# A change to a kernel

A Trainium2 kernel in Tile. Each change is traced through the code before it is run; then its result is given, and at the end why.

## The inputs

From the reference program:

~~~python
D_MODEL = 1024
BATCH = 1
SEQ = 256
DEPTH = 1
GRID_W = 64
CTX_LEN = 256
NH_M = 4
DQK_M = D_MODEL // 8
DV_M = D_MODEL // 4
MLSTM_CHUNK = 128
NH_D = 8
DH_D = D_MODEL // 16
Q_BLOCK = 128
ROPE_BASE = 10000.0
N_EXPERTS = 32
TOP_K = 4
D_FF = D_MODEL
SWIGLU_LIMIT = 7.0
SWIGLU_ALPHA = 1.702
EXPERT_BLOCK = 128
NORM_EPS = 1e-6
SPLIT_SIZES = (NH_M * DQK_M, NH_M * DQK_M, NH_M * DV_M, 4 * NH_M, NH_M * DV_M,
               NH_D * 2 * DH_D, NH_D * 2 * DH_D, NH_D * 2 * DH_D, D_MODEL, D_MODEL)
IN_COLS = sum(SPLIT_SIZES)
kernel_name = 'hybrid_mlstm_diffattn_moe_dit'
_drawn_inputs = setup_inputs
def setup_inputs(seed: int = 0) -> dict:
    key = jax.random.key(seed)
    ks = jax.random.split(key, 24)
    def nrm(k, shape, scale):
        return jax.random.normal(k, shape, jnp.float32) * scale
    L = DEPTH
    gate_base = jnp.array([0.0, 3.0, 0.0, 3.0], jnp.float32)[None, :, None]
    return {
        'x': nrm(ks[0], (BATCH, SEQ, D_MODEL), 1.0),
        'c': nrm(ks[1], (BATCH, D_MODEL), 1.0),
        'ctx': nrm(ks[2], (BATCH, CTX_LEN, D_MODEL), 1.0),
        'c_ctx': nrm(ks[3], (D_MODEL,), 1.0),
        'ada_w': nrm(ks[4], (L, D_MODEL, 6 * D_MODEL), 0.5 * D_MODEL ** -0.5),
        'ada_b': nrm(ks[5], (L, 6 * D_MODEL), 0.02),
        'norm1_g': 1.0 + nrm(ks[6], (L, D_MODEL), 0.02),
        'norm2_g': 1.0 + nrm(ks[7], (L, D_MODEL), 0.02),
        'w_in': nrm(ks[8], (L, D_MODEL, IN_COLS), D_MODEL ** -0.5),
        'mlstm_gate_b': (gate_base + nrm(ks[9], (L, 4, NH_M), 0.1)).reshape(L, 4 * NH_M),
        'mlstm_norm_g': 1.0 + nrm(ks[10], (L, NH_M, DV_M), 0.02),
        'diff_lambda': nrm(ks[11], (L, 4, DH_D), 0.1),
        'diff_norm_g': 1.0 + nrm(ks[12], (L, NH_D, 2 * DH_D), 0.02),
        'w_branch_a': nrm(ks[13], (L, NH_M * DV_M, D_MODEL), (NH_M * DV_M) ** -0.5),
        'w_branch_b': nrm(ks[14], (L, NH_D * 2 * DH_D, D_MODEL), (NH_D * 2 * DH_D) ** -0.5),
        'w_out': nrm(ks[15], (L, D_MODEL, D_MODEL), D_MODEL ** -0.5),
        'router_w': nrm(ks[16], (L, D_MODEL, N_EXPERTS), D_MODEL ** -0.5),
        'router_b': nrm(ks[17], (L, N_EXPERTS), 0.01),
        'exp_w1': nrm(ks[18], (L, N_EXPERTS, D_MODEL, 2 * D_FF), D_MODEL ** -0.5),
        'exp_b1': nrm(ks[19], (L, N_EXPERTS, 2 * D_FF), 0.01),
        'exp_w2': nrm(ks[20], (L, N_EXPERTS, D_FF, D_MODEL), D_FF ** -0.5),
        'exp_b2': nrm(ks[21], (L, N_EXPERTS, D_MODEL), 0.01),
        'final_norm_g': 1.0 + nrm(ks[22], (D_MODEL,), 0.02),
    }
def setup_inputs(seed=0):
    import zlib
    import numpy as np
    out = dict(_drawn_inputs(seed))
    spreads = {}
    factors = {'norm1_g': 4.405,
     'norm2_g': 2.976,
     'mlstm_norm_g': 8.0,
     'diff_lambda': 3.401,
     'diff_norm_g': 7.324,
     'router_b': 5.248,
     'exp_b1': 8.0,
     'exp_b2': 61.249,
     'final_norm_g': 8.2}
    for name, (base, spread) in spreads.items():
        noise = np.random.default_rng([zlib.crc32(name.encode()), seed]).standard_normal(out[name].shape)
        drawn = base * np.exp(spread * noise) if base else spread * noise
        out[name] = jnp.asarray(drawn.astype(out[name].dtype))
    for name, factor in factors.items():
        out[name] = (out[name] * factor).astype(out[name].dtype)
    return out
~~~

## The kernel

This version passes the check below. Parts that the changes do not touch are left out, as marked.

~~~python
from contextlib import ExitStack
import numpy as np
import concourse.bass as bass
import concourse.tile as tile
from concourse import mybir
from concourse.bass import ds
from concourse._compat import with_exitstack
F32 = mybir.dt.float32
F32R = mybir.dt.float32r
BF16 = mybir.dt.bfloat16
I32 = mybir.dt.int32
AF = mybir.ActivationFunctionType
OP = mybir.AluOpType
AX = mybir.AxisListType
PSUM = bass.MemoryType.PSUM
DRAM = bass.MemoryType.DRAM
D = 1024
KT = D // 128
T = 256
CTX = 256
E = 32
CAP = 64
EPS = 1e-6
LAM_INIT = 0.2
NEG = -1.0e30
R1, R2, LOOK = 4, 14, 2
PER_M, PER_D = 5, 5
FAR = 4096.0
HOMES = dict(xc=[0], wk=[1, 2], mk=[3], mv=[4, 5], sums=[6, 7], hm=[8], dk=[1, 3], dv=[2, 4], og=[0], ah=[6], al=[7],
             od=[5], tg=[8, 0], bh=[1], bl=[2], yh=[3], yl=[4], wo=[6, 7])
ORDER = (1, 2, 3, 9, 0, 0, 0, 0, 5, 6, 12, 4, 10, 11, 7, 8, 13, 14)
C_MQ, C_MK, C_MV, C_G, C_O, C_DQ, C_DK, C_DV, C_P8, C_P9 = (
    0, 512, 1024, 2048, 2064, 3088, 4112, 5136, 6160, 7184)
K_ID, K_TRI, K_IOTA, K_FOLD = 0, 128, 256, 320
K_N = 352
F_MF, F_MB, F_COS, F_SIN = 0, 256, 512, 768
F_N = 1024
SWAP16 = [(i + 16) % 32 for i in range(32)]
def const_blocks():
    c = np.zeros((128, K_N), np.float32)
    f = np.zeros((128, F_N), np.float32)
    p = np.arange(128)
    c[:, K_ID:K_ID + 128] = np.eye(128)
    c[:, K_TRI:K_TRI + 128] = p[:, None] < p[None, :]
    c[:, K_IOTA:K_IOTA + 64] = np.arange(64)
    c[:, K_FOLD:K_FOLD + 32] = p[:, None] % 32 == np.arange(32)
    allow = p[:, None] <= p[None, :]
    for b in range(2):
        f[:, F_MF + 128 * b:F_MF + 128 * b + 128] = np.where(allow, 0.0, NEG)
        f[:, F_MB + 128 * b:F_MB + 128 * b + 128] = np.where(allow.T, 0.0, NEG)
    t = np.arange(T)
    inv = np.float32(10000.0) ** (-np.arange(16, dtype=np.float32) / np.float32(16))
    row = (t // 64).astype(np.float32)
    col = (t % 64).astype(np.float32)
    for ch in range(128):
        ang = ((row if ch % 64 < 32 else col) * inv[ch % 16]).astype(np.float32)
        f[ch, F_COS:F_COS + 256] = np.cos(ang)
        f[ch, F_SIN:F_SIN + 256] = np.sin(ang) * (-1.0 if ch % 32 < 16 else 1.0)
    return c, f
class Work:
    def __init__(self):
        self.live = []
    def add(self, gen):
        self.live.append(gen)
        return gen
    def tick(self):
        for g in list(self.live):
            if next(g, self) is self:
                self.live.remove(g)
    def finish(self, name, named):
        while name not in named or named[name] in self.live:
            self.tick()
def pipe(units, period):
    units, live, t = list(units), [], 0
    while units or live:
        if units and t % period == 0:
            live.append(units.pop(0))
        for g in list(live):
            if next(g, pipe) is pipe:
                live.remove(g)
        t += 1
        yield
@with_exitstack
def hybrid_layer(ctx: ExitStack, tc, a, out, dbg=None):
    nc = tc.nc
    mm = nc.tensor.matmul
    tr = nc.tensor.transpose
    dve, act, pool = nc.vector, nc.scalar, nc.gpsimd
    ENG = mybir.EngineType
    ctx.enter_context(tc.manual_schedule())
    def dump(name, ap):
        if dbg and name in dbg:
            nc.gpsimd.dma_start(dbg[name], ap)
    def lanes(ap):
        return ap.bitcast(F32)
    def rsqrt(y, v, t):
        dve.tensor_scalar(y.bitcast(I32), v.bitcast(I32), -0.5, 1597463007.0, op0=OP.mult, op1=OP.add)
        dve.tensor_tensor(out=t, in0=y, in1=y, op=OP.mult)
        dve.tensor_tensor(out=t, in0=t, in1=v, op=OP.mult)
        dve.scalar_tensor_tensor(t, t, -10.0 / 3.0, t, op0=OP.add, op1=OP.mult)
        dve.scalar_tensor_tensor(y, t, 5.0, y, op0=OP.add, op1=OP.mult)
        dve.tensor_tensor(out=t, in0=y, in1=y, op=OP.mult)
        dve.scalar_tensor_tensor(t, t, -27.0 / 1024.0, v, op0=OP.mult, op1=OP.mult)
        dve.scalar_tensor_tensor(y, t, 0.5625, y, op0=OP.add, op1=OP.mult)
    def rstd_of(pool_, ssq, n, shape, name):
        v = pool_.tile(shape, F32, name=name + "v", bufs=1)
        y = pool_.tile(shape, F32, name=name + "y", bufs=1)
        t = pool_.tile(shape, F32, name=name + "t", bufs=1)
        dve.tensor_scalar(v, ssq, 1.0 / n, EPS, op0=OP.mult, op1=OP.add)
        rsqrt(y, v, t)
        return y
    def bcast(dst, src, off=0, n=D):
        nc.gpsimd.dma_start(dst, bass.AP(tensor=src.tensor, offset=src.offset + off, ap=[[0, 128], [1, n]]))
    keep = ctx.enter_context(tc.tile_pool(name="keep", bufs=1))
    ring = ctx.enter_context(tc.tile_pool(name="ring", bufs=R1))
    dram = ctx.enter_context(tc.tile_pool(name="dram", bufs=1, space=DRAM))
    def piece(src_ap, k, n, pool_=None, tile_=None):
        w = tile_ if tile_ is not None else (pool_ or ring).tile([128, 2048], F32, name="w", tag="w")
        v = w[:, 0:k * n].rearrange("p (k n) -> p k n", k=k)
        nc.sync.dma_start(v, src_ap)
        return v
    fr = ExitStack()
    early = ctx.enter_context(tc.tile_pool(name="early", bufs=1))
    four = fr.enter_context(tc.tile_pool(name="four", bufs=3))
    tmp2 = fr.enter_context(tc.tile_pool(name="tmp2", bufs=6))
    big = [fr.enter_context(tc.tile_pool(name="big%d" % i, bufs=1)) for i in range(9)]
    homes = {k: list(v) for k, v in HOMES.items()}
    stg = fr.enter_context(tc.tile_pool(name="stg", bufs=3))
    sm = fr.enter_context(tc.tile_pool(name="sm", bufs=1))
    upool = fr.enter_context(tc.tile_pool(name="upool", bufs=1))
    ps_acc = ctx.enter_context(tc.tile_pool(name="ps_acc", bufs=4, space=PSUM))
    ps_s = fr.enter_context(tc.tile_pool(name="ps_s", bufs=1, space=PSUM))
    ps_p = fr.enter_context(tc.tile_pool(name="ps_p", bufs=2, space=PSUM))
    def b8(shape, name, dtype=F32):
        return big[homes[name].pop(0)].tile(shape, dtype, name=name, tag="b8")
    def f4(shape, name):
        return four.tile(shape, F32, name=name, tag="f4")
    def t2(shape, name):
        return tmp2.tile(shape, F32, name=name, tag="t2")
    def acc():
        return ps_acc.tile([128, 512], F32, name="acc", tag="acc")
    def pp():
        return ps_p.tile([128, 512], F32, name="pp", tag="pp")
    cst = keep.tile([128, K_N], F32, name="cst")
    x1 = keep.tile([128, 2, D], F32, name="x1")
    u2 = keep.tile([128, 2, D], F32, name="u2")
    gate = keep.tile([128, 2, E], F32, name="gate")
    sel = keep.tile([128, 2, E], BF16, name="sel")
    posm = keep.tile([128, 2, E], F32, name="posm")
    cnt = keep.tile([1, 1], I32, name="cnt")
    ones = keep.tile([128, 128], F32, name="ones")
    ident = cst[:, K_ID:K_ID + 128]
    fcst = early.tile([128, F_N], F32, name="fcst", tag="ea")
    cc = sm.tile([128, KT, 2], F32, name="cc")
    nc.sync.dma_start(cc, a["cT"])
    nc.sync.dma_start(cst, a["consts"])
    nc.sync.dma_start(x1, a["x"].rearrange("(m p) d -> p m d", p=128))
    xc = b8([128, 2, D], "xc")
    nc.sync.dma_start(xc, a["ctx"].rearrange("(m p) d -> p m d", p=128))
    small = {}
    def load_small(*names):
        for n in names:
            small[n] = sm.tile(list(a[n].shape), F32, name=n)
            nc.sync.dma_start(small[n], a[n])
    load_small("ng1T", "ada_bT")
    sil = sm.tile([128, KT, 32], F32, name="sil")
    pool.memset(sil, 0.0)
    pool.memset(ones, 1.0)
    trib = sm.tile([128, 128], BF16, name="trib")
    oneb = sm.tile([128, 128], BF16, name="oneb")
    B2T = sm.tile([128, KT], F32, name="B2T")
    th = sm.tile([128, KT, 2], F32, name="th")
# ... lines 173 to 175 left out
    ssq = sm.tile([128, 4], F32, name="ssq1")
# ... lines 177 to 187 left out
    S0 = ps_s.tile([128, 2, 512], F32, name="S", tag="S")
    A1 = sm.tile([128, 2, KT], F32, name="A1")
    B1 = sm.tile([128, 2, KT], F32, name="B1")
# ... lines 191 to 194 left out
    def ada_load(n):
        for _ in range(n):
            if quarters:
                j, h = quarters.pop(0)
                w = ring.tile([128, 2048], F32, name="w", tag="w")
                v = w.rearrange("p (k s n) -> p k s n", k=4, s=2)
                for s in range(2):
                    nc.sync.dma_start(v[:, :, s], a["ada_w"][512 * h:512 * h + 512, 1024 * s + 256 * j:1024 * s + 256 * j + 256]
                                      .rearrange("(k p) n -> p k n", p=128))
                aw[j, h] = v
# ... lines 205 to 217 left out
        over = lambda v: v[:, None, c].to_broadcast([128, 2, 2])
# ... lines 219 to 221 left out
    uh = upool.tile([128, KT, 512], F32R, name="uh")
    ul = upool.tile([128, KT, 512], F32R, name="ul")
    us, xt = {}, {}
    def xpose(k):
        xt[k] = pp()
        for m in range(4):
            mm(xt[k][:, m * 128:(m + 1) * 128], xm[m][:, k * 128:(k + 1) * 128], dg[m], start=True, stop=True)
    def u_first(k):
        us[k] = t2([128, 512], "u")
        for m, s in ((0, slice(256, 512)), (1, slice(0, 256))):
            if k % 2 == 0:
                dve.tensor_scalar(us[k][:, s], xt[k][:, s], A1[:, m, k:k + 1], B1[:, m, k:k + 1],
                                  op0=OP.mult, op1=OP.add)
            else:
                act.activation(us[k][:, s], xt[k][:, s], AF.Identity, scale=A1[:, m, k:k + 1], bias=B1[:, m, k:k + 1])
    def u_second(k):
        act.copy(uh[:, k], us[k])
        dve.tensor_tensor(out=ul[:, k], in0=us[k], in1=lanes(uh[:, k]), op=OP.subtract)
    work = Work()
    mrow = dram.tile([8, 512], F32, name="mrow")
    def ada_rest():
        for b in (1, 2):
            sums = b8([128, 4, 512], "sums")
            for k in range(KT):
                w = piece(a["ada_w"][k * 128:(k + 1) * 128, 2048 * b:2048 * b + 2048].rearrange("p (k n) -> p k n", k=4),
                          4, 512)
                yield
                for g in range(4):
                    if k == 0:
                        dve.tensor_scalar(sums[:, g], w[:, g], sil[:, k, 0:1], None, op0=OP.mult)
                    else:
                        dve.scalar_tensor_tensor(sums[:, g], w[:, g], sil[:, k, 0:1], sums[:, g], op0=OP.mult, op1=OP.add)
                    yield
            m = t2([128, 512], "adab")
            nc.sync.dma_start(m, bass.AP(tensor=a["ada_b"].tensor, offset=a["ada_b"].offset + 2048 * b,
                                         ap=[[512, 4], [0, 32], [1, 512]]))
            yield
            yield
            ps = pp()
            for g in range(4):
                mm(ps[32 * g:32 * g + 32], ones[:, 0:32], sums[:, g], start=True, stop=True)
            dve.tensor_tensor(out=m, in0=ps, in1=m, op=OP.add)
            nc.gpsimd.dma_start(mrow[4 * b - 4:4 * b], m[0:128:32])
    Gc = sm.tile([128, 4, 64], F32, name="Gc")
    enm = sm.tile([128, 2, 64], F32, name="enm")
    gG = early.tile([64, 512], F32, name="gG", tag="eb")
    gN = early.tile([64, 512], F32, name="gN", tag="ec")
    nlam = sm.tile([128, 1], F32, name="nlam")
    def lam_work():
        lamr = t2([128, 256], "lamr")
        bcast(lamr, a["lam"], n=256)
        yield
        lp = t2([128, 64], "lp")
        le = sm.tile([128, 2], F32, name="le")
        for i in range(2):
            dve.scalar_tensor_tensor(lp, lamr[:, i * 128:i * 128 + 64], 1.0, lamr[:, i * 128 + 64:i * 128 + 128],
                                     op0=OP.mult, op1=OP.mult, accum_out=le[:, i:i + 1])
        act.activation(le, le, AF.Exp)
        dve.scalar_tensor_tensor(nlam, le[:, 1:2], -LAM_INIT, le[:, 0:1], op0=OP.add, op1=OP.subtract)
    def gates_work(pg):
        gf = t2([64, 512], "gf")
        gi = t2([64, 512], "gi")
        for dst, r in ((gf, 0), (gi, 64)):
            act.copy(dst[0:32], pg[r:r + 32])
            for h in range(2):
                dve.tensor_copy(dst[32:64, h * 256:h * 256 + 256], pg[r + 32:r + 64, h * 256:h * 256 + 256][:, ::-1])
        yield
        ge = t2([64, 512], "ge")
        dve.scalar_tensor_tensor(ge, gf, -1.0, gf, op0=OP.mult, op1=OP.min)
        act.activation(ge, ge, AF.Exp)
        yield
        dve.tensor_scalar(ge, ge, 1.0, None, op0=OP.add)
        act.activation(ge, ge, AF.Ln)
        yield
        dve.scalar_tensor_tensor(gf, gf, 0.0, ge, op0=OP.min, op1=OP.subtract)
        gF = t2([64, 512], "gF")
        dve.tensor_tensor_scan(gF, gf, gf, 0.0, op0=OP.add, op1=OP.min)
        yield
        pool.tensor_tensor(out=gi, in0=gi, in1=gF, op=OP.subtract)
        yield
        gM = t2([64, 512], "gM")
        dve.tensor_tensor_scan(gM, gi, gi, 0.0, op0=OP.max, op1=OP.max)
        yield
        pool.tensor_tensor(out=gF[:, 256:512], in0=gF[:, 256:512], in1=gM[:, 256:512], op=OP.add)
        for r, rv in ((slice(0, 32), 1), (slice(32, 64), -1)):
            for h in range(2):
                pool.tensor_copy(gG[r, h * 256:h * 256 + 256], gi[r, h * 256:h * 256 + 256][:, ::rv])
            pool.tensor_scalar(gN[r, 0:256], gM[r, 256:512][:, ::rv], -1.0, None, op0=OP.mult)
            pool.tensor_copy(gN[r, 256:512], gF[r, 256:512][:, ::rv])
            yield
        for _ in range(12):
            yield
        pt = pp()
        for b in range(4):
            tr(pt[:, b * 64:b * 64 + 64], gG[:, b * 128:b * 128 + 128], ident[0:64, 0:64])
        for b in range(2):
            tr(pt[:, 256 + b * 64:256 + b * 64 + 64], gN[:, 256 + b * 128:256 + b * 128 + 128], ident[0:64, 0:64])
        dve.tensor_copy(Gc, pt[:, 0:256].rearrange("p (b r) -> p b r", b=4))
        act.activation(enm, pt[:, 256:384].rearrange("p (b r) -> p b r", b=2), AF.Exp, scale=-1.0)
    St = {}
    hm_ = []
    dd = sm.tile([128, 2, 8], F32, name="dd")
    def mlstm_unit(h, d):
# ... lines 325 to 327 left out
        if d == 0:
            St[h] = ps_s.tile([128, 4, 256], F32, name="S", tag="S")
            for b in range(4):
                mm(St[h][:, b], mk[:, h, b * 128:b * 128 + 128], mq[:, h], start=True, stop=True)
        S = St[h]
# ... lines 333 to 355 left out
        for tt in range(2):
# ... lines 357 to 376 left out
    ssm = sm.tile([128, 2, 4], F32, name="ssm")
    def to_chan(src, gcol, vh, vl, ks):
        for k in ks:
            p = pp()
            for tt in range(2):
                tr(p[:, tt * 128:tt * 128 + 128], src(tt, k), ident)
            act.activation(vh[:, k], p[:, 0:256], AF.Copy, scale=gcol[:, k:k + 1])
            dve.scalar_tensor_tensor(vl[:, k], p[:, 0:256], gcol[:, k:k + 1], lanes(vh[:, k]),
                                     op0=OP.mult, op1=OP.subtract)
            yield
# ... lines 387 to 401 left out
    sso = sm.tile([128, 2, 8], F32, name="sso")
    def diff_unit(c, h, tt):
# ... lines 404 to 407 left out
        S = ps_s.tile([128, 2, 512], F32, name="S", tag="S")
# ... lines 409 to 412 left out
        mx = sm.tile([128, 8], F32, name="mx", bufs=2)
        dve.tensor_reduce(out=mx[:, 0:2], in_=S, op=OP.max, axis=AX.X)
        dve.tensor_scalar(mx[:, 0:2], mx[:, 0:2], -0.125, None, op0=OP.mult)
        P = [t2([128, 512], "P") for _ in range(2)]
# ... lines 417 to 444 left out
    def diff_post(c):
        od = od_[0]
        rso = rstd_of(sm, sso[:, :, 4 * c:4 * c + 4], 128, [128, 2, 4], "rso%d" % c)
        yield
        dve.tensor_tensor(out=od[:, :, 4 * c:4 * c + 4], in0=od[:, :, 4 * c:4 * c + 4],
                          in1=rso[:, :, :, None].to_broadcast([128, 2, 4, 128]), op=OP.mult)
        yield
        if c == 0:
            br["bh"] = b8([128, KT, 256], "bh", F32R)
            br["bl"] = b8([128, KT, 256], "bl", F32R)
        yield from to_chan(lambda tt, k: od[:, tt, k], dng8, br["bh"], br["bl"], range(4 * c, 4 * c + 4))
    ALLT, LAT = (0, 512), (256, 512)
    w_in = a["w_in"]
    class Chunk:
        def __init__(self, src, c0, kind, toks, evac, u=None, done=None, before=None, width=512, tail=None,
                     later=None, place=None):
            self.place = place
            self.ws = {}
            self.mid = None
            self.src, self.c0, self.kind, self.toks, self.evac = src, c0, kind, toks, evac
# ... lines 465 to 471 left out
        def load(self, i):
            self.ws[i] = piece(self.src[i * 512:i * 512 + 512, self.c0:self.c0 + 512]
                               .rearrange("(k p) n -> p k n", p=128), 4, 512,
                               tile_=self.place(i) if self.place else None)
        def split(self, k):
# ... lines 477 to 481 left out
            else:
                if k % 4 == 0 and k // 4 not in self.ws:
                    self.load(k // 4)
                raw = self.ws[k // 4][:, k % 4]
            wh = stg.tile([128, 512], F32R, name="wh")
            wl = stg.tile([128, 512], F32R, name="wl")
# ... lines 488 to 490 left out
        def step(self, k):
# ... lines 492 to 497 left out
            for j in range(self.n):
                if self.kind == "tok":
                    s = slice(t0 + j * 128, t0 + j * 128 + 128)
                    mm(self.ps[j], vh[:, k, s], wh, start=st, stop=False)
                    mm(self.ps[j], vh[:, k, s], wl, start=False, stop=False)
                    mm(self.ps[j], vl[:, k, s], wh, start=False, stop=sp)
                else:
                    c = slice(j * 128, j * 128 + 128)
                    if self.half:
                        o, f, g = self.ps[j // 2][:, j % 2 * 256:j % 2 * 256 + 256], st and j % 2 == 0, True
                    else:
                        o, f, g = self.ps[j], st, False
                    mm(o, wh[:, c], vh[:, k, t0:t1], start=f, stop=False, skip_group_check=g)
                    mm(o, wh[:, c], vl[:, k, t0:t1], start=False, stop=False, skip_group_check=g)
                    mm(o, wl[:, c], vh[:, k, t0:t1], start=False, stop=sp, skip_group_check=g)
            if k == KT - 1:
                if self.tail:
# ... lines 515 to 522 left out
    def add(*args, **kw):
        chunks.append(Chunk(*args, **kw))
    named = {}
    def start(name, gen):
        named[name] = work.add(gen)
    def need(*names):
        def f():
            for n in names:
                work.finish(n, named)
        return f
    def two(t, k):
        return t[:, k:k + 2].rearrange("p k t -> p (k t)")
    mk = b8([128, 4, 512], "mk")
    mng5 = sm.tile([128, KT], F32, name="mng5")
    dng8 = sm.tile([128, KT], F32, name="dng8")
    def start_a():
        load_small("gate_b", "mngT", "dngT", "rw", "rb")
        nc.sync.dma_start(fcst, a["fconsts"])
        pool.tensor_copy(trib, cst[:, K_TRI:K_TRI + 128])
        pool.memset(oneb, 1.0)
        pool.tensor_scalar(mng5, small["mngT"], 0.5, None, op0=OP.mult)
        pool.tensor_scalar(dng8, small["dngT"], 1.0 - LAM_INIT, None, op0=OP.mult)
        start("ada", ada_rest())
        start("lam", lam_work())
    add(w_in, C_MK, "chan", ALLT, lambda j, p: act.copy(mk[:, j], p), done=start_a,
        place=lambda i: b8([128, 2048], "wk"))
    add(a["w_g"], 0, "chan", ALLT, lambda j, p: start("gates", gates_work(p)), width=128,
        tail=lambda ps: mm(ps[0], small["gate_b"], ones[0:1, 0:1].to_broadcast([1, 512]), start=False, stop=True))
    mv = []
    for c in range(2):
# ... lines 553 to 556 left out
        def ev_v(j, p, v=v):
            (act.copy if j % 2 else dve.tensor_copy)(v[:, j, :, 0:256], p.rearrange("p (h d) -> p h d", h=2))
        add(w_in, C_MV + 512 * c, "tok", ALLT, ev_v)
    mq = f4([128, 4, 256], "mq")
    def attention():
        yield from pipe([mlstm_unit(h, d) for h in range(4) for d in range(2)], PER_M)
        while og is None:
            yield
        start("mp", mlstm_post())
        for c in range(2):
            while c not in dvs:
                yield
            yield from pipe([diff_unit(c, h, tt) for h in range(4) for tt in range(2)], PER_D)
            start("dp%d" % c, diff_post(c))
    def start_m():
        need("gates")()
        start("attn", attention())
# ... lines 574 to 577 left out
    def rope(x):
        n = x.shape[1]
        t = t2([128, n, 256], "rt")
        cb, sb = (v[:, None, :].to_broadcast([128, n, 256]) for v in (cosb, sinb))
        for i in range(n):
            dve.stream_shuffle(t[:, i], x[:, i], SWAP16)
        pool.tensor_tensor(out=x, in0=x, in1=cb, op=OP.mult)
        dve.tensor_tensor(out=t, in0=t, in1=sb, op=OP.mult)
        pool.tensor_tensor(out=x, in0=x, in1=t, op=OP.add)
    def rope_work(x):
        for i in range(2):
            yield
            rope(x[:, 2 * i:2 * i + 2])
    def diff_chunks(c):
        def ev_k(j, p):
            if j == 0:
                dks[c] = b8([128, 4, 512], "dk")
            (act.copy if j % 2 else dve.tensor_copy)(dks[c][:, j], p)
        add(w_in, C_DK + 512 * c, "chan", ALLT, ev_k, later=lambda ps: rope_work(dks[c][:, :, 256:512]))
        def ev_q(j, p):
            if j == 0:
                dqs[c] = f4([128, 4, 256], "dq")
            act.copy(two(dqs[c], 2 * j), p)
        add(w_in, C_DQ + 512 * c, "chan", LAT, ev_q, later=lambda ps: rope_work(dqs[c]))
        def ev_v(j, p):
            if j == 0:
                dvs[c] = b8([128, 4, 512], "dv")
            (act.copy if j % 2 else dve.tensor_copy)(dvs[c][:, j], p)
# ... lines 606 to 609 left out
        def ev_g(j, p, c=c):
            if not og_:
                og_.append(b8([128, 2, D], "og"))
            s = slice(c * 512, c * 512 + 512)
            act.activation(og_[0][:, j, s], p, AF.Tanh, scale=0.5)
            pool.tensor_scalar(og_[0][:, j, s], og_[0][:, j, s], 1.0, None, op0=OP.add)
        def start_p():
            nonlocal og
            og = og_[0]
# ... lines 619 to 624 left out
            def ev_t(j, p, t=t, c=c):
                if not t:
                    t.append(b8([128, KT, 256], "tg"))
                act.activation(two(t[0], 4 * c + 2 * j), p, AF.Tanh, scale=0.5)
            add(w_in, c0 + 512 * c, "chan", LAT, ev_t)
    def loads_a():
        load_rows()
        for i in range(2):
            chunks[-2].load(i)
        g2r = early.tile([128, D], F32, name="g2r", tag="ea")
        rows_.append(g2r)
        nc.sync.dma_start(g2r, bass.AP(tensor=mrow.tensor, offset=mrow.offset + 3 * D, ap=[[0, 128], [1, D]]))
    for c in range(2):
        def ev_a(j, p, c=c):
            t = two(t8[0], 4 * c + 2 * j)
            dve.scalar_tensor_tensor(t, t, 1.0, p, op0=OP.add, op1=OP.mult)
        add(a["w_a"], 512 * c, "chan", (0, 256), ev_a, u=lambda: (br["ah"], br["al"]),
            before=loads_a if c else need("ada"))
    b1_ = []
    def before_b():
        b1_.append(early.tile([128, 512], F32, name="b1s", tag="eb"))
        nc.sync.dma_start(b1_[0], a["b1"])
        router_const()
        for i in range(2):
            chunks[-1].load(i)
    for c in range(2):
        def ev_b(j, p, c=c):
            k = 4 * c + 2 * j
            if k == 0:
                br["yh"] = b8([128, KT, 256], "yh", F32R)
                br["yl"] = b8([128, KT, 256], "yl", F32R)
            t = two(t9[0], k)
            dve.scalar_tensor_tensor(t, t, 1.0, p, op0=OP.add, op1=OP.mult)
        def late_b(ps, c=c):
            for j in range(2):
                k = 4 * c + 2 * j
                t, yh = two(t8[0], k), two(br["yh"], k)
                pool.tensor_tensor(out=t, in0=t, in1=two(t9[0], k), op=OP.add)
                act.copy(yh, t)
                dve.tensor_tensor(out=two(br["yl"], k), in0=t, in1=lanes(yh), op=OP.subtract)
                yield
            if c:
                for i in range(2):
                    yield from scaled_columns(chunks[-1].ws[i])
        add(a["w_b"], 512 * c, "chan", (0, 256), ev_b, u=lambda: (br["bh"], br["bl"]),
            before=need("dp0") if c == 0 else before_b, later=late_b)
    rows_ = []
    def router_const():
        p = pp()
        for k in range(KT):
            mm(p[:, 0:E], B2T[:, k:k + 1].to_broadcast([128, 128]), small["rw"][:, k], start=(k == 0), stop=False)
        mm(p[:, 0:E], ones[0:1, 0:128], small["rb"], start=False, stop=True)
        act.copy(Rc, p[:, 0:E])
    def load_rows():
        rows = upool.tile([128, 4, D], F32, name="rows", tag="uh")
        rows_.append(rows)
        for i in range(3):
            bcast(rows[:, i], mrow, i * D)
        bcast(rows[:, 3], a["ng2"])
        nc.gpsimd.dma_start(B2T, bass.AP(tensor=mrow.tensor, offset=mrow.offset + D, ap=[[1, 128], [128, KT]]))
        pool.tensor_scalar(rows[:, 0], rows[:, 0], 0.5, None, op0=OP.mult)
        pool.tensor_scalar(rows[:, 2], rows[:, 2], 1.0, None, op0=OP.add)
        pool.tensor_tensor(out=rows[:, 2], in0=rows[:, 2], in1=rows[:, 3], op=OP.mult)
    wo_ = []
    def place_o(c, i):
        if c:
            return b8([128, 2048], "wo")
        if not wo_:
            wo_.append(upool.tile([128, 2, 2048], F32, name="wo", tag="ul"))
        return wo_[0][:, i]
    ss2 = sm.tile([128, 4], F32, name="ss2")
    Rc = sm.tile([128, E], F32, name="Rc")
    def biased(bias):
        G = [acc() for _ in range(2)]
        for f in range(4):
            mm(G[f // 2][64 * (f % 2):64 * (f % 2) + 64], *bias(f), start=True, stop=False)
        return G
    def bias_of(e):
        return biased(lambda f: (ident[:, f * E + e:f * E + e + 1].to_broadcast([128, CAP]), b1_[0]))
    rs2_ = []
    u2T_, plg_ = [], []
    def router_turn(c, tt):
        if not u2T_:
            u2T_.append(upool.tile([128, 2, KT, 128], F32, name="u2T", tag="ul"))
            plg_.append([pp(), pp()])
        u2T = u2T_[0]
        p = acc()
        for k in range(4):
            tr(p[:, k * 128:k * 128 + 128], u2[:, tt, c * 512 + k * 128:c * 512 + k * 128 + 128], ident)
        act.copy(u2T[:, tt, 4 * c:4 * c + 4].rearrange("p k t -> p (k t)"), p)
    def router_part(c, tt):
        for k in range(4 * c, 4 * c + 4):
            mm(plg_[0][tt][:, 0:E], u2T_[0][:, tt, k], small["rw"][:, k], start=(k == 0), stop=(k == KT - 1))
    def scaled_columns(v):
        for k in range(4):
            yield
            pool.tensor_tensor(out=v[:, k], in0=v[:, k], in1=rows_[0][:, 0, 512:1024], op=OP.mult)
    for c in range(2):
        def late_o(ps, c=c):
            s = slice(c * 512, c * 512 + 512)
            rows = rows_[0]
            for j in range(2):
                if c == 0:
                    dve.tensor_tensor(out=ps[j], in0=ps[j], in1=rows[:, 0, s], op=OP.mult)
                    dve.tensor_tensor(out=x1[:, j, s], in0=x1[:, j, s], in1=ps[j], op=OP.add)
                else:
                    dve.tensor_tensor(out=x1[:, j, s], in0=x1[:, j, s], in1=ps[j], op=OP.add)
                if c == 0:
# ... lines 733 to 738 left out
            if c == 1:
                sst = sm.tile([128, 2], F32, name="sst")
# ... lines 741 to 756 left out
    first = chunks[0]
# ... lines 758 to 778 left out
    for i, (ch, k) in enumerate(steps):
        if i < KT - 2:
            continue
        while ahead <= min(i + LOOK, len(steps) - 1):
            steps[ahead][0].split(steps[ahead][1])
            ahead += 1
# ... lines 785 to 794 left out
    rows = rows_[0]
    plg, rs2 = plg_[0], rs2_[0]
    G0 = bias_of(0)
    def u2_dve(tt, hf):
        s = slice(hf * 512, hf * 512 + 512)
        dve.scalar_tensor_tensor(u2[:, tt, s], u2[:, tt, s], rs2[:, tt:tt + 1], rows[:, 1, s], op0=OP.mult, op1=OP.add)
    def u2_act(tt, hf):
        s = slice(hf * 512, hf * 512 + 512)
        act.activation(u2[:, tt, s], u2[:, tt, s], AF.Copy, scale=rs2[:, tt:tt + 1])
        pool.tensor_tensor(out=u2[:, tt, s], in0=u2[:, tt, s], in1=rows[:, 1, s], op=OP.add)
# ... lines 805 to 807 left out
    lgp = sm.tile([128, 2, E], F32, name="lgp")
    for tt in range(2):
        dve.scalar_tensor_tensor(lgp[:, tt], plg[tt][:, 0:E], rs2[:, tt:tt + 1], Rc, op0=OP.mult, op1=OP.add)
    iota = cst[:, K_IOTA:K_IOTA + 64]
    def onehots(P, pcols, n):
        dve.tensor_tensor(out=P, in0=iota[:, None, None, :].to_broadcast([128, 2, n, CAP]),
                          in1=pcols[:, :, :, None].to_broadcast([128, 2, n, CAP]), op=OP.is_equal)
    P0 = keep.tile([128, 2, 2, CAP], F32, name="P0")
    top = sm.tile([128, 2, 8], F32, name="top")
    gt = sm.tile([128, 2, E], F32, name="gt")
    eq = sm.tile([128, 2, E], F32, name="eq")
    ngt = sm.tile([128, 2, 4], F32, name="ngt")
    ce = sm.tile([128, 2, E], F32, name="ce")
    for tt in range(2):
        dve.max(out=top[:, tt], in_=lgp[:, tt])
    v4 = top[:, :, 3:4].to_broadcast([128, 2, E])
    dve.tensor_tensor(out=gt, in0=lgp, in1=v4, op=OP.is_gt)
    dve.tensor_tensor(out=eq, in0=lgp, in1=v4, op=OP.is_equal)
    dve.tensor_reduce(out=ngt[:, :, 0], in_=gt, op=OP.add, axis=AX.X)
    for tt in range(2):
        dve.tensor_tensor_scan(ce[:, tt], ones[:, 0:E], eq[:, tt], ngt[:, tt, 0:1], op0=OP.mult, op1=OP.add)
    dve.scalar_tensor_tensor(eq, ce, 4.0, eq, op0=OP.is_le, op1=OP.mult)
    dve.tensor_tensor(out=sel, in0=gt, in1=eq, op=OP.add)
    off = sm.tile([128, 2, E], F32, name="off", tag="ce")
    dve.tensor_scalar(off, sel, -float(FAR), float(FAR), op0=OP.mult, op1=OP.add)
    ppos = acc()
    mm(ppos[:, 0:E], trib, sel[:, 0], start=True, stop=True)
    mm(ppos[:, E:2 * E], oneb, sel[:, 0], start=True, stop=False)
    mm(ppos[:, E:2 * E], trib, sel[:, 1], start=False, stop=True)
    dve.tensor_tensor(out=posm, in0=ppos[:, 0:2 * E].rearrange("p (t e) -> p t e", t=2), in1=off, op=OP.add)
    onehots(P0, posm[:, :, 0:2], 2)
    u2_dve(0, 1)
    mm(ppos[:, 2 * E:3 * E], oneb, sel[:, 0], start=True, stop=False)
    mm(ppos[:, 2 * E:3 * E], oneb, sel[:, 1], start=False, stop=True)
    dump("u2", u2)
    dump("posm", posm)
    dump("lg", lgp)
    def gates_of():
        for tt in range(2):
            dve.tensor_scalar(ngt[:, tt, 1:2], top[:, tt, 0:1], -1.0, None, op0=OP.mult)
            act.activation(gate[:, tt], lgp[:, tt], AF.Exp, bias=ngt[:, tt, 1:2])
        for tt in range(2):
            dve.scalar_tensor_tensor(gate[:, tt], gate[:, tt], 1.0, sel[:, tt], op0=OP.mult, op1=OP.mult,
                                     accum_out=ngt[:, tt, 2:3])
            dve.reciprocal(ngt[:, tt, 3:4], ngt[:, tt, 2:3])
            dve.tensor_scalar(gate[:, tt], gate[:, tt], ngt[:, tt, 3:4], None, op0=OP.mult)
        cmx = sm.tile([1, 8], F32, name="cmx")
        dve.max(out=cmx, in_=ppos[0:1, 2 * E:3 * E])
        dve.tensor_copy(cnt, cmx[:, 0:1])
        dump("gate", gate)
    gates_of()
    fr.close()
    tp = lambda name, bufs, **kw: ctx.enter_context(tc.tile_pool(name=name, bufs=bufs, reuse_waits="tile", **kw))
    ring2 = [tp("ring2_%d" % i, 1) for i in range(R2)]
    mo = tp("mo", 1)
    mt = tp("mt", 1)
    ps_m = tp("ps_m", 1, space=PSUM)
    nth = [0]
    def epiece(src, k, n):
        i = nth[0] % (R1 + R2)
        nth[0] += 1
        return piece(src, k, n, tile_=slot(i))
    def slot(i):
        if ORDER[i] == 0:
            return ring.tile([128, 2048], F32, name="w", tag="w")
        return slot2(ORDER[i])
    def slot2(i):
        return ring2[i - 1].tile([128, 2048 + 16 * (i - 4 in HOMES["mv"])], F32, name="v%d_" % i)[:, 0:2048]
    bank1 = lambda n, bufs=1: ps_m.tile([128, 512], F32, name=n, tag=n, bufs=bufs)
    g2r = rows_[1]
    b2s = mo.tile([E, D], F32, name="b2s", tag="b2")
    nc.gpsimd.dma_start(b2s, a["b2"])
    gT = early.tile([E, 256], F32, name="gT", tag="ec")
    def gather(P, n):
        XG = mt.tile([128, KT, n * CAP], F32, name="XG", tag="XG")
        for hf in range(2):
            p = bank1("pga", 2).rearrange("p (k s) -> p k s", k=4)
            for kk in range(4):
                k = hf * 4 + kk
                for tt in range(2):
                    mm(p[:, kk, 0:n * CAP], u2[:, tt, k * 128:k * 128 + 128],
                       P[:, tt].rearrange("p e s -> p (e s)"), start=(tt == 0), stop=(tt == 1))
            (act.copy if hf else dve.tensor_copy)(XG[:, hf * 4:hf * 4 + 4], p[:, :, 0:n * CAP])
        return XG
    def gated(P, gcols, n):
        PG = mt.tile([128, 2, n + 1, CAP], F32, name="PG", tag="PG")
        dve.tensor_tensor(out=PG[:, :, 0:n], in0=P, in1=gcols[:, :, :, None].to_broadcast([128, 2, n, CAP]),
                          op=OP.mult)
        pool.tensor_copy(PG[:, :, n], PG[:, :, 0])
        return PG
    def transposed(PG, n):
        PGT = mt.tile([128, 4, 128], F32, name="PGT", tag="PGT", bufs=2)
        p4 = bank1("ptr")
        for i in range(4):
            s = i // 2 if n == 2 else 0
            tr(p4[:, i * 128:i * 128 + 128], PG[:, i % 2, s:s + 2].rearrange("p e s -> p (e s)"), ident)
        act.copy(PGT.rearrange("p i t -> p (i t)"), p4)
        return PGT
    def expert(XG, sw, G, w1p, w2p, between):
        for k in range(KT):
            w = w1p(k)
            for f in range(4):
                mm(G[f // 2][64 * (f % 2):64 * (f % 2) + 64], XG[:, k, sw * CAP:sw * CAP + CAP],
                   w[:, f * 512:f * 512 + 512], start=False, stop=(k == KT - 1))
        g = mt.tile([128, 512], F32, name="eg")
        s = mt.tile([128, 512], F32, name="es")
        l = mt.tile([128, 512], F32, name="el")
        dve.tensor_scalar(g, G[0], 7.0, None, op0=OP.min)
        act.activation(s, g, AF.Sigmoid, scale=1.702)
        dve.tensor_scalar(l, G[1], 7.0, -7.0, op0=OP.min, op1=OP.max)
        dve.scalar_tensor_tensor(l, l, 1.0, g, op0=OP.add, op1=OP.mult)
        dve.tensor_tensor(out=l, in0=l, in1=s, op=OP.mult)
# ... lines 920 to 923 left out
        aT_ = mt.tile([128, 4, 128], F32, name="eaT")
        act.copy(aT_.rearrange("p j s -> p (j s)"), pt_)
        Y = bank1("py")
# ... lines 927 to 934 left out
    def evac_y(Y2, Y, sw):
        for dh in range(2):
            r = slice(64 * (dh ^ sw), 64 * (dh ^ sw) + 64)
            dve.tensor_tensor(out=Y2[r, dh], in0=Y[r], in1=g2r[r, dh * 512:dh * 512 + 512], op=OP.mult)
    def scatter(PGT, Y2, parts):
        for tt in range(2):
            for dh in range(2):
                p = acc()
                mm(p, PGT[parts[dh], 2 * dh + tt, :], Y2[parts[dh], dh], start=True, stop=True)
                s = slice(dh * 512, dh * 512 + 512)
                dve.tensor_tensor(out=x1[:, tt, s], in0=x1[:, tt, s], in1=p, op=OP.add)
    def pair_in(pr):
        P = mt.tile([128, 2, 2, CAP], F32, name="P", tag="P")
        onehots(P, posm[:, :, 2 * pr:2 * pr + 2], 2)
        return P, gated(P, gate[:, :, 2 * pr:2 * pr + 2], 2)
    XG = gather(P0, 2)
    PG = gated(P0, gate[:, :, 0:2], 2)
    def out_bias():
        pgt = bank1("ptr")
        for tt in range(2):
            tr(pgt[0:E, tt * 128:tt * 128 + 128], gate[:, tt], ident)
        act.copy(gT, pgt[0:E, 0:256])
        for dh in range(2):
            s = slice(dh * 512, dh * 512 + 512)
            for tt in range(2):
                p = acc()
                mm(p, gT[:, tt * 128:tt * 128 + 128], b2s[:, s], start=True, stop=True)
                t = mt.tile([128, 512], F32, name="es")
                dve.tensor_tensor(out=t, in0=p, in1=g2r[:, s], op=OP.mult)
                dve.tensor_tensor(out=x1[:, tt, s], in0=x1[:, tt, s], in1=t, op=OP.add)
    pend = PGT = None
    full = (slice(0, 128), slice(0, 128))
    for pr in range(E // 2):
        nxt = {}
        Y2 = mt.tile([128, 2, 512], F32, name="Y2")
        for sw in range(2):
            e = 2 * pr + sw
            w2c = {}
            def w1p(k):
                return epiece(a["w1"][e, k * 128:(k + 1) * 128, :].rearrange("p (k n) -> p k n", k=1), 1, 2048)[:, 0]
            def w2p(kf):
                if kf % 2 == 0:
                    w2c[0] = epiece(a["w2"][e, kf * 128:kf * 128 + 256, :].rearrange("(k p) n -> p k n", p=128),
                                    2, 1024)
                return w2c[0][:, kf % 2]
            def between():
                if sw == 0:
                    if pend:
                        scatter(*pend)
                    else:
                        out_bias()
                    if pr == 0:
                        nxt["PGT0"] = transposed(PG, 2)
                    if pr + 1 < E // 2:
                        nxt["P"] = pair_in(pr + 1)
                elif pr + 1 < E // 2:
                    nxt["XG"] = gather(nxt["P"][0], 2)
                    nxt["PGT"] = transposed(nxt["P"][1], 2)
            Y = expert(XG, sw, G0 if e == 0 else bias_of(e), w1p, w2p, between)
            evac_y(Y2, Y, sw)
        pend = nxt["PGT0"] if pr == 0 else PGT, Y2, full
        if pr == 1:
            fng = mo.tile([128, D], F32, name="fng", tag="b2")
            nc.sync.dma_start(fng, bass.AP(tensor=a["fng"].tensor, offset=a["fng"].offset, ap=[[0, 128], [1, D]]))
        if "XG" in nxt:
            XG, PGT = nxt["XG"], nxt["PGT"]
    scatter(*pend)
    most = nc.values_load(cnt[0:1, 0:1], min_val=0, max_val=T)
    with tc.If(most > CAP):
        scr = dram.tile([E, 2, 128, 2], F32, name="scr")
        for i, t in enumerate((posm, gate)):
            for tt in range(2):
                nc.gpsimd.dma_start(scr[:, i, :, tt].rearrange("e p -> p e"), t[:, tt])
        with tc.For_i(0, E, 1) as e:
            pg2 = mt.tile([128, 2, 2], F32, name="pg2")
            nc.gpsimd.dma_start(pg2, scr[ds(e, 1)].rearrange("o i p t -> p (o i) t"))
            b1e = slot2(1)[0:1, :].rearrange("p (f n) -> p f n", f=4)
            nc.gpsimd.dma_start(b1e, a["b1"].rearrange("(f e) n -> e f n", e=E)[ds(e, 1)])
            for r in range(1, T // CAP):
                dve.tensor_scalar(pg2[:, 0], pg2[:, 0], -float(CAP), None, op0=OP.add)
                P = mt.tile([128, 2, 1, CAP], F32, name="P", tag="P")
                onehots(P, pg2[:, 0, :, None], 1)
                XG = gather(P, 1)
                PGT = transposed(gated(P, pg2[:, 1, :, None], 1), 1)
                w2c = {}
                def w1p(k):
                    return piece(a["w1"][ds(e, 1), k * 128:(k + 1) * 128, :].rearrange("o p n -> p o n"),
                                 1, 2048, tile_=slot2(2 + k % 8))[:, 0]
                def w2p(kf):
                    if kf % 2 == 0:
                        w2c[0] = piece(a["w2"][ds(e, 1), kf * 128:kf * 128 + 256, :]
                                       .rearrange("o (k p) n -> p (o k) n", p=128), 2, 1024,
                                       tile_=slot2(10 + kf // 2))
                    return w2c[0][:, kf % 2]
                Y = expert(XG, 0, biased(lambda f: (ones[0:1, 0:CAP], b1e[:, f])), w1p, w2p, lambda: None)
                Y2 = mt.tile([128, 2, 512], F32, name="Y2")
                evac_y(Y2, Y, 0)
                scatter(PGT, Y2, (slice(0, 64), slice(64, 128)))
    ssf = mt.tile([128, 2, 2], F32, name="ssf")
    parts = [(tt, dh, slice(dh * 512, dh * 512 + 512)) for tt in range(2) for dh in range(2)]
    for tt, dh, s in parts:
        j = mt.tile([128, 512], F32, name="el" if tt else "es")
        if tt:
            dve.scalar_tensor_tensor(j, x1[:, tt, s], 1.0, x1[:, tt, s], op0=OP.mult, op1=OP.mult,
                                     accum_out=ssf[:, tt, dh:dh + 1])
        else:
            act.activation(j, x1[:, tt, s], AF.Square, accum_out=ssf[:, tt, dh:dh + 1])
    sft = mt.tile([128, 2], F32, name="sft")
    dve.tensor_tensor(out=sft, in0=ssf[:, :, 0], in1=ssf[:, :, 1], op=OP.add)
    rsf = rstd_of(mt, sft, D, [128, 2], "rsf")
    for tt, dh, s in parts:
        if dh == 0:
            pool.tensor_tensor(out=x1[:, tt, s], in0=x1[:, tt, s], in1=fng[:, s], op=OP.mult)
            act.activation(x1[:, tt, s], x1[:, tt, s], AF.Copy, scale=rsf[:, tt:tt + 1])
        else:
            dve.scalar_tensor_tensor(x1[:, tt, s], x1[:, tt, s], rsf[:, tt:tt + 1], fng[:, s], op0=OP.mult, op1=OP.mult)
        nc.sync.dma_start(out[tt * 128:(tt + 1) * 128, s], x1[:, tt, s])
def layout(i):
    f = lambda v: np.ascontiguousarray(np.asarray(v, dtype=np.float32))
    kt = lambda v: f(np.asarray(v).reshape(KT, 128).T)
    r = {}
    r["x"] = f(i["x"]).reshape(T, D)
    r["ctx"] = f(i["ctx"]).reshape(CTX, D)
    r["cT"] = f(np.stack([kt(i["c"]), kt(i["c_ctx"])], axis=-1))
    r["consts"], r["fconsts"] = const_blocks()
    r["ada_w"] = f(i["ada_w"]).reshape(D, 6 * D)
    r["ada_b"] = f(i["ada_b"]).reshape(6 * D)
    r["ada_bT"] = f(f(i["ada_b"]).reshape(48, 128)[0:16].T).reshape(128, 2, KT)
    r["ng1T"] = kt(i["norm1_g"])
    r["ng2"] = f(i["norm2_g"]).reshape(D)
    w_in = f(i["w_in"]).reshape(D, -1)
    r["w_in"] = w_in
    wg = np.zeros((D, 128), np.float32)
    gb = np.zeros((1, 128), np.float32)
    b = f(i["mlstm_gate_b"]).reshape(4, 4)
    for src, dst in ((1, 0), (3, 32), (0, 64), (2, 96)):
        wg[:, dst:dst + 4] = w_in[:, C_G + 4 * src:C_G + 4 * src + 4]
        gb[0, dst:dst + 4] = b[src]
    r["w_g"] = f(wg.reshape(KT, 128, 128).transpose(1, 0, 2))
    r["gate_b"] = gb
    r["mngT"] = kt(i["mlstm_norm_g"])
    r["dngT"] = kt(i["diff_norm_g"])
    r["lam"] = f(i["diff_lambda"]).reshape(256)
    r["w_a"] = f(i["w_branch_a"]).reshape(D, D)
    r["w_b"] = f(i["w_branch_b"]).reshape(D, D)
    r["w_o"] = f(i["w_out"]).reshape(D, D)
    r["rw"] = f(f(i["router_w"]).reshape(KT, 128, E).transpose(1, 0, 2))
    r["rb"] = f(i["router_b"]).reshape(1, E)
    r["w1"] = f(i["exp_w1"]).reshape(E, D, 2 * D)
    r["b1"] = f(f(i["exp_b1"]).reshape(E, 4, 512).transpose(1, 0, 2)).reshape(128, 512)
    r["w2"] = f(i["exp_w2"]).reshape(E, D, D)
    r["b2"] = f(i["exp_b2"]).reshape(E, D)
    r["fng"] = f(i["final_norm_g"]).reshape(D)
    return r
def kernel(**inputs):
    import concourse.bacc as _bacc
    from concourse.bass_utils import run_bass_kernel_spmd as _run
    nc = _bacc.Bacc("TRN2", target_bir_lowering=False, num_devices=1)
    arrays, args = {}, {}
    for name, v in layout(inputs).items():
        arrays["in_%s_dram" % name] = v
        args[name] = nc.dram_tensor("in_%s_dram" % name, v.shape, F32, kind="ExternalInput").ap()
    out = nc.dram_tensor("out_0_dram", (T, D), F32, kind="ExternalOutput").ap()
    with tile.TileContext(nc) as tc:
        hybrid_layer(tc, args, out)
    r = _run(nc, [arrays], core_ids=[0])
    return r.results[0]["out_0_dram"].reshape(1, T, D)
~~~

## The check

Each version is built for the chip and then run in the instruction-level simulator with its race detector on. The run must end, and the outputs must be finite and agree with the reference within bounds. A version can fail by a data race, a semaphore race, a deadlock, NaN or inf, wrong values, a read of memory that it has not written, or a refusal by the build. The simulator fills memory that was never written with NaN and refuses most reads of bytes that still belong to an earlier tile. Tile gives a tile its slot at its first write; tiles of one tag take their slots in the order in which the code first writes them, while other ready work may be reordered; a deadlock over slots is found when the kernel is built.

## Change 1, to the kernel above

~~~diff
--- before.py
+++ after.py
@@ -23,12 +23,12 @@
 EPS = 1e-6
 LAM_INIT = 0.2
 NEG = -1.0e30
-R1, R2, LOOK = 4, 14, 2
+R1, R2, R3, LOOK = 4, 15, 2, 2
 PER_M, PER_D = 5, 5
 FAR = 4096.0
 HOMES = dict(xc=[0], wk=[1, 2], mk=[3], mv=[4, 5], sums=[6, 7], hm=[8], dk=[1, 3], dv=[2, 4], og=[0], ah=[6], al=[7],
              od=[5], tg=[8, 0], bh=[1], bl=[2], yh=[3], yl=[4], wo=[6, 7])
-ORDER = (1, 2, 3, 9, 0, 0, 0, 0, 5, 6, 12, 4, 10, 11, 7, 8, 13, 14)
+ORDER = (-1, -1, 1, 2, 3, 9, 0, 0, 0, 0, 5, 6, 12, 4, 10, 11, 7, 8, 13, 14, 15)
 C_MQ, C_MK, C_MV, C_G, C_O, C_DQ, C_DK, C_DV, C_P8, C_P9 = (
     0, 512, 1024, 2048, 2064, 3088, 4112, 5136, 6160, 7184)
 K_ID, K_TRI, K_IOTA, K_FOLD = 0, 128, 256, 320
@@ -113,6 +113,7 @@
         nc.gpsimd.dma_start(dst, bass.AP(tensor=src.tensor, offset=src.offset + off, ap=[[0, 128], [1, n]]))
     keep = ctx.enter_context(tc.tile_pool(name="keep", bufs=1))
     ring = ctx.enter_context(tc.tile_pool(name="ring", bufs=R1))
+    spare = ctx.enter_context(tc.tile_pool(name="spare", bufs=R3))
     dram = ctx.enter_context(tc.tile_pool(name="dram", bufs=1, space=DRAM))
     def piece(src_ap, k, n, pool_=None, tile_=None):
         w = tile_ if tile_ is not None else (pool_ or ring).tile([128, 2048], F32, name="w", tag="w")
@@ -272,7 +273,7 @@
         bcast(lamr, a["lam"], n=256)
         yield
         lp = t2([128, 64], "lp")
-        le = sm.tile([128, 2], F32, name="le")
+        le = sm.tile([128, 2], F32, name="le", tag="ssq1")
         for i in range(2):
             dve.scalar_tensor_tensor(lp, lamr[:, i * 128:i * 128 + 64], 1.0, lamr[:, i * 128 + 64:i * 128 + 128],
                                      op0=OP.mult, op1=OP.mult, accum_out=le[:, i:i + 1])
@@ -864,10 +865,12 @@
     ps_m = tp("ps_m", 1, space=PSUM)
     nth = [0]
     def epiece(src, k, n):
-        i = nth[0] % (R1 + R2)
+        i = nth[0] % (R1 + R2 + R3)
         nth[0] += 1
         return piece(src, k, n, tile_=slot(i))
     def slot(i):
+        if ORDER[i] == -1:
+            return spare.tile([128, 2048], F32, name="ws", tag="ws")
         if ORDER[i] == 0:
             return ring.tile([128, 2048], F32, name="w", tag="w")
         return slot2(ORDER[i])
@@ -1001,13 +1004,12 @@
     scatter(*pend)
     most = nc.values_load(cnt[0:1, 0:1], min_val=0, max_val=T)
     with tc.If(most > CAP):
-        scr = dram.tile([E, 2, 128, 2], F32, name="scr")
+        scr = dram.tile([128, 2, 2, E], F32, name="scr")
         for i, t in enumerate((posm, gate)):
-            for tt in range(2):
-                nc.gpsimd.dma_start(scr[:, i, :, tt].rearrange("e p -> p e"), t[:, tt])
+            nc.gpsimd.dma_start(scr[:, i], t)
         with tc.For_i(0, E, 1) as e:
             pg2 = mt.tile([128, 2, 2], F32, name="pg2")
-            nc.gpsimd.dma_start(pg2, scr[ds(e, 1)].rearrange("o i p t -> p (o i) t"))
+            nc.gpsimd.dma_start(pg2, scr[:, :, :, ds(e, 1)].rearrange("p i t o -> p i (t o)"))
             b1e = slot2(1)[0:1, :].rearrange("p (f n) -> p f n", f=4)
             nc.gpsimd.dma_start(b1e, a["b1"].rearrange("(f e) n -> e f n", e=E)[ds(e, 1)])
             for r in range(1, T // CAP):
@@ -1089,7 +1091,7 @@
 def kernel(**inputs):
     import concourse.bacc as _bacc
     from concourse.bass_utils import run_bass_kernel_spmd as _run
-    nc = _bacc.Bacc("TRN2", target_bir_lowering=False, num_devices=1)
+    nc = _bacc.Bacc("TRN2", target_bir_lowering=False, num_devices=1, dynamic_dma_scratch_size=1024)
     arrays, args = {}, {}
     for name, v in layout(inputs).items():
         arrays["in_%s_dram" % name] = v
~~~

### Trace

1. Hunks in order.
- Constants: R2 goes from 14 to 15, R3=2 is new, and ORDER is rewritten with two -1 entries and a 15.
- A new pool `spare` (bufs=2) sits between `ring` and `dram`.
- `le` takes tag "ssq1" in `sm`.
- `epiece` takes its index modulo R1+R2+R3, and `slot` serves -1 from `spare`, tag "ws", [128, 2048] F32.
- In the overflow branch, `scr` becomes [128, 2, 2, E], with one write per source and a new read into `pg2`.
- The Bacc call gains `dynamic_dma_scratch_size=1024`.
PSUM tags and explicit semaphores are untouched.

2. ORDER against the modulus. The entries are -1, -1, 1, 2, 3, 9, 0, 0, 0, 0, 5, 6, 12, 4, 10, 11, 7, 8, 13, 14, 15, which is 21. R1+R2+R3 = 4+15+2 = 21. There are two -1 for two `spare` buffers and four 0 for four `ring` buffers, and each of 1 to 15 occurs once. `ring2` has 15 pools, so `ring2[i - 1]` reaches index 14. All indices are legal.

3. Rotation by hand. Expert 0 takes 8 pieces of w1 (indices 0 to 7: spare, spare, 1, 2, 3, 9, ring, ring) and 4 of w2 (8 to 11: ring, ring, 5, 6). Expert 1 takes w1 at 12 to 19 (12, 4, 10, 11, 7, 8, 13, 14) and w2 from 20 (slot 15), then 0, 1, 2 (spare, spare, 1). Expert 31 starts at 31*12 = 372, and 372 mod 21 = 15. Could a wrapped slot be needed while still in use? It returns 21 pieces later, more than one expert's 12, so its matmuls are written earlier on TensorE. The load waits on that release and nothing those matmuls need stands behind it. No cycle arises.

4. `w2c[0]` holds one piece for two kf steps. The slot is not reassigned until 21 pieces later, so the second read still sees its own tile. Shapes also match: all three sources of `slot` yield 2048 columns, and `piece` views k*n = 2048.

5. Space in the front part, in bytes per partition.
- keep: 1408+8192+8192+256+128+256+32+512+1024 = 20000.
- ring 32768, spare 16384, early 4096+2048+2048 = 8192.
- four 12288, tmp2 12288.
- big: 7*8192 + 2*8256 = 73856, taking the mv width from the 16 extra words in `slot2`.
- stg 12288, upool 32768.
The sum without `sm` is 220832. With 224 KiB active and a 1024-byte scratch, about 228,200 remains, leaving about 7,400 for `sm`. The printed `sm` tiles, padded to 32 bytes, come to about 7072: `sil`, `Gc` and `rw` at 1024 each, `enm` and `gate_b` at 512 each, router tiles of 128 to 256, the rest at 32 to 64. About 300 bytes stay for tiles in left-out lines (the other rstd_of triples are 96 each). The full total cannot be formed, and no printed line shows an excess. The `le` sharing saves exactly one 32-byte slot, consistent with a tight but real fit.

6. Space after `fr.close()`: keep, ring, spare and early total 77344. Fifteen slots are 15*8192 + 2*64 = 123008. mo has 4096. mt: XG 4096, PG 1536, PGT 4096, eg/es/el 6144, eaT 2048, P 1024, Y2 4096, small ones 192, which is 23232. The total is 227680 against about 228,200, leaving about 500 bytes. It fits on the printed tiles.

7. Slot 15 over old bytes. The 15 slots lie over the front pools: 1 to 3 over four and tmp2, 4 to 12 over big, 13 and 14 over stg and part of sm, 15 over the rest of sm and the start of upool. Can its load run before those bytes are free? `tp` opens the pool with `reuse_waits="tile"`, and the load is piece 20, whose old tenants (`rows`, `lgp`, `ngt`, `top`) have their last accessors written before `fr.close()`. mo and mt move by 8192 further into upool, where `rows` and `u2T` are likewise finished before. `g2r` and `b1_` live in `early`, which stays open.

8. `spare` opens on `ctx` before `fr`, so pool nesting is kept. It has no tenant in the front; its first write is the sync DMA of piece 0, and the matmul reads after that.

9. `le` in the slot of `ssq`. Name and tag agree in this code: `off` shares with name "ce" through tag="ce". `le` needs [128, 2], which is 8 bytes, inside the 16 of `ssq`. `ssq` belongs to the first norm. Is it read after `le` is written? `lam_work` starts from `start_a`, the `done` of the first chunk, whose operand already depends on the normalised input. The consumers of `ssq` are in left-out lines 177 to 187 or near them; the printed part shows none later. Both halves of `le` are written by `accum_out` before `act.activation(le, le, AF.Exp)`.

10. `scr` layout. The write `scr[:, i] <- t` is [128, 2, 32] on both sides, covering i=0 (posm) and i=1 (gate), so all 128*2*2*32 elements are written. The read `scr[:, :, :, ds(e, 1)]` is [128, 2, 2, 1], rearranged to p i (t o) = [128, 2, 2], the shape of `pg2`. Merging t (step 32) with o (count 1) is a single step. pg2[p, 0, t] = posm[p, t, e] and pg2[p, 1, t] = gate[p, t, e], the same values as before for e = 0, 15 and 31. The DRAM tile carries the write-to-read dependency. Nothing is unwritten or misordered.

11. The 1024-byte scratch. The Trainium skill's DMA page puts SWDGE descriptors of 16 bytes in rings in an SBUF carveout, and its hang page warns that too many descriptors for that carveout on the Pool queue can hang. 1024/16 = 64 entries per partition of a ring. The old scr write of 128*32 single elements made 4096/16 = 256 per engine; the new write has contiguous 256-byte rows, 8 per engine plus completion. The new read makes 512/16 = 32 plus completion. The broadcasts make 8 plus completion.

12. A further case is `B2T`: ap [[1,128],[128,KT]] gives 1024 four-byte runs, 64 per engine, 65 with the completion descriptor. Does that overflow? The skill does not say how the scratch size divides into ring entries, nor that a ring must hold a whole DMA at once. This stays the one open risk, on unknown builder behaviour, not a shown fault.

13. Weighing: rotation, reuse, `scr` indices and the after-front space all close. The riskiest new access is the load into slot 15 over old sm and upool bytes, closed by `reuse_waits="tile"`. The residual doubt is the small scratch with `B2T` and the tight front sum. The forecast is that the version passes.

Verdict before the run: it passes the check (chance of passing: 71 in 100).

### Result

The version was refused by the build.

~~~text
ValueError: DMA of tensor B2T_146 needs 1024 descriptors, 65 per DMA engine including its semaphore entry when spread over all 16 engines; the Pool's descriptor ring holds 62 data descriptors plus one semaphore entry per engine, so at most 992 data descriptors in all. One descriptor moves the last dimension of the access pattern, a run of 1 element(s) of 4 bytes, and the other dimensions repeat it 1024 times in total (access pattern [[8, 128], [1, 8], [1, 1]]). Split this dma_start into several smaller ones (along the last dimension for a long row, along the first for many rows).
  line 1100, in kernel: with tile.TileContext(nc) as tc:
~~~

## Trying a fix

Step 12 raised this fault and left it open. Its 65 entries for `B2T` are the message's 65, above 62 plus one, the ring under `dynamic_dma_scratch_size=1024`. Each DMA needs at most 992 data descriptors; splitting the columns keeps the scratch size. No other printed Pool DMA exceeds 512.

~~~diff
--- before.py
+++ after.py
@@ -683,5 +683,7 @@
             bcast(rows[:, i], mrow, i * D)
         bcast(rows[:, 3], a["ng2"])
-        nc.gpsimd.dma_start(B2T, bass.AP(tensor=mrow.tensor, offset=mrow.offset + D, ap=[[1, 128], [128, KT]]))
+        for i in range(2):
+            nc.gpsimd.dma_start(B2T[:, 4 * i:4 * i + 4], bass.AP(tensor=mrow.tensor, offset=mrow.offset + D + 512 * i,
+                                                                 ap=[[1, 128], [128, 4]]))
         pool.tensor_scalar(rows[:, 0], rows[:, 0], 0.5, None, op0=OP.mult)
         pool.tensor_scalar(rows[:, 2], rows[:, 2], 1.0, None, op0=OP.add)
~~~

Each half moves 128 * 4 = 512 single elements, 32 per engine and 33 with the semaphore entry, so both fit. The offsets `D` and `D + 512` cover the same 1024 values once, in disjoint columns of `B2T`, and Tile makes `router_const` wait for both. The overflow read into `pg2` also makes 512. The remaining risk is a hidden fault: the tight front space with left-out `sm` tiles, or the shared `ssq1` slot. Chance of passing: 87 in 100.

The patched version passed the check.

The pass confirms that two loads of 512 descriptors fit the ring, and that no further fault stops this build or run, so the tight front space and the shared `ssq1` slot passed too; the version was not run on a chip. The patch cures the fault: the same values reach `B2T`. It gives up no part of the change and costs one more Pool DMA. No other printed DMA needs mending.

## Why change 1 failed

The rule is a limit on each DMA issued from Pool: its entries on one engine, the semaphore entry included, have to fit the descriptor ring, whose size follows the scratch. The figure of 62 comes from the message; what takes the one entry between 62 + 1 and 1024/16 = 64 is not printed. Before change 1, the default scratch size protected this same line.

On a chip. The build refuses this version, so no program exists and nothing reaches a chip.

The trace in hindsight. Step 12 found the very DMA and the right count, "64 per engine, 65 with the completion descriptor", and then set it aside as "unknown builder behaviour, not a shown fault". It left open whether a ring has to hold a whole DMA. Step 11 had already divided 1024/16 = 64 entries; 65 exceeds 64 even before any reserved entry, and the hang page that step 11 cites names descriptor overflow on the Pool queue as a cause of hangs. That was enough to rank the `B2T` load on the small ring as the first risk. The exact 62 was not printed.

Step 11's count for the old `scr` write holds: 4096/16 = 256 per engine in each call is far over 64, which suggests why the change reshaped `scr`. That was a hint that the limit binds each DMA, and step 12 did not use it. Step 13 then named the slot 15 load the riskiest new access and left the scratch as "residual doubt".

To carry over. When a change shrinks the Pool's DMA scratch, count the descriptors per engine, semaphore entry included, of every DMA issued from `gpsimd`, unchanged ones too, and check that the count stays below scratch bytes over 16 (here at most 63 of 64, by the message); a source or a destination whose elements are strided costs one descriptor per element.
